# A change to a kernel

A Trainium2 kernel in raw Bass for eight cores. Each change is traced through the code before it is run; then its result is given, and at the end why.

## The inputs

From the reference program:

~~~python
D_MODEL = 1024
BATCH = 8
SEQ = 4096
DEPTH = 2
D_CONV = D_MODEL
CONV_WIDTH = 3
RET_HEADS = 4
RET_QK_DIM = 128
RET_V_DIM = 256
RET_QK = RET_HEADS * RET_QK_DIM
RET_V = RET_HEADS * RET_V_DIM
CHUNK = 128
ROPE_BASE = 10000.0
D_FF = 4 * D_MODEL
EPS = 1e-6
MAX_START = 1024
IN_SIZES = (D_CONV, D_CONV, D_CONV, RET_QK, RET_QK, RET_V, RET_V, D_MODEL, D_MODEL)
D_IN = 3 * D_CONV + 2 * RET_QK + 2 * RET_V + 2 * D_MODEL
def setup_inputs(seed: int = 0) -> dict:
    key = jax.random.key(seed)
    ks = jax.random.split(key, 14)
    f32 = jnp.float32
    def dense(k, fan_in, fan_out):
        return jax.random.normal(k, (DEPTH, fan_in, fan_out), f32) * (fan_in ** -0.5)
    def gain(k, shape):
        return 1.0 + 0.02 * jax.random.normal(k, shape, f32)
    x = jax.random.normal(ks[0], (BATCH, SEQ, D_MODEL), f32)
    start = jax.random.randint(ks[1], (BATCH, 1), 0, MAX_START, dtype=jnp.int32)
    positions = (start + jnp.arange(SEQ, dtype=jnp.int32)[None, :]).astype(jnp.int32)
    return {
        "x": x,
        "positions": positions,
        "norm_mix": gain(ks[2], (DEPTH, D_MODEL)),
        "w_in": dense(ks[3], D_MODEL, D_IN),
        "conv_w": jax.random.normal(ks[4], (DEPTH, CONV_WIDTH, D_CONV), f32) * (CONV_WIDTH ** -0.5),
        "w_conv_out": dense(ks[5], D_CONV, D_MODEL),
        "ret_norm": gain(ks[6], (DEPTH, RET_V)),
        "w_ret_out": dense(ks[7], RET_V, D_MODEL),
        "w_o": dense(ks[8], D_MODEL, D_MODEL),
        "norm_mlp": gain(ks[9], (DEPTH, D_MODEL)),
        "w_up": dense(ks[10], D_MODEL, D_FF),
        "w_down": dense(ks[11], D_FF, D_MODEL),
        "norm_final": gain(ks[12], (D_MODEL,)),
    }
~~~

## The kernel

This version passes the check below. Parts that the changes do not touch are left out, as marked.

~~~python
import numpy as np
from collections import deque
from contextlib import ExitStack
import concourse.bass as bass
import concourse.mybir as mybir
from concourse.bass_utils import run_bass_kernel_spmd
F32 = mybir.dt.float32
BF16 = mybir.dt.bfloat16
I32 = mybir.dt.int32
AF = mybir.ActivationFunctionType
ALU = mybir.AluOpType
PI = float(np.pi)
P = 128
T = 1024
TH = 512
G = 4
NCH = 8
D = 1024
L = 2
H = 4
EPS = 1e-6
NB = 7
NBLK = 38
O_CB, O_CC, O_CU, O_Q, O_K, O_V, O_G, O_GA, O_GB = 0, 1024, 2048, 3072, 3584, 4096, 5120, 6144, 7168
C_ID = 0
C_MASK = 128
C_DQ = 640
C_DK = 644
C_INVF = 648
C_MH = 712
NCONST = 716
GC = [float((1.0 - 2.0 ** (-5.0 - h)) ** 128.0) for h in range(4)]
PL = 48
P_NF = L * PL
NPAR = P_NF + 1024
B_CONV, B_PROJ, B_E, B_WO, B_MLP = 0, 6, 12, 20, 22
CONV = ("cc", "cu", "cb")
PROJ = ("q", "k", "v0", "v1", "g0", "g1")
MERGE = ("ga", "gb", "yc", "yr")
def layer_blocks():
# ... lines 41 to 46 left out
    for q in range(2):
        blocks += [("w_in", 0, O_GA + q * 512), ("w_in", 0, O_GB + q * 512),
                   ("w_conv_out", 0, q * 512), ("w_ret_out", 0, q * 512)]
    for cb in range(2):
        blocks.append(("w_o", 0, cb * 512))
    for hf in range(2):
        for j in range(4):
            blocks.append(("w_up", 0, (hf * 4 + j) * 512))
        for cb in range(2):
            for kg in range(2):
                blocks.append(("w_down", (hf * 16 + kg * 8) * 128, cb * 512))
    assert len(blocks) == NBLK
    return blocks
class Count:
    def __init__(self, sem):
        self.sem = sem
        self.n = 0
        self.at = {}
    def mark(self, event, by=1):
        self.n += by
        self.at[event] = self.n
class Banks:
    def __init__(self):
        self.order = deque(range(8))
        self.turns = [0] * 8
        self.at = {}
    def take(self, group):
        b = self.order.popleft()
        t = self.turns[b]
        self.turns[b] += 1
        self.at[group] = (b, t)
        self.order.append(b)
        return b, t
def beside_conv(p, l, c, part):
    s = []
    if p == 0:
        if part == "cb":
            if c == 0:
                s = [("presq", p, 1, 0), ("pre", p, 1, 0), ("presq", p, 1, 1), ("pre", p, 1, 1)]
            elif c < 3:
                s = [("tr", p, 1, c - 1), ("presq", p, 1, c + 1), ("pre", p, 1, c + 1)]
            else:
                s = [("tr", p, 1, 2), ("tr", p, 1, 3)]
    elif l == 0:
        if (c, part) == (0, "cc"):
            s = [("presq", p, 1, 2)]
        elif (c, part) == (0, "cb"):
            s = [("tr", p, 1, 1), ("pre", p, 1, 2)]
        elif (c, part) == (1, "cb"):
            s = [("tr", p, 1, 2)]
        elif (c, part) == (2, "cc"):
            s = [("presq", p, 1, 3)]
        elif (c, part) == (2, "cu"):
            s = [("pre", p, 1, 3)]
        elif (c, part) == (3, "cc"):
            s = [("tr", p, 1, 3)]
    elif (c, part) == (0, "cu"):
        s = [("tr", p, 1, 3)]
    return s
def pass_steps(it, l, ntiles):
    p = it * L + l
    last = p + 1 == ntiles * L
    s = []
    if p == 0:
        s += [("ldx", 0, a, g) for a in range(2) for g in range(G)]
        for g in range(G):
            s += [("presq", 0, 0, g), ("pre", 0, 0, g), ("tr", 0, 0, g)]
        s.append(("trig", 0))
    for q in range(2):
        for a in range(2):
            for c in range(4 * q, 4 * q + 4):
                for part in ("cc", "cu", "cb"):
                    s.append((part, p, a, c))
                    if (q, a) == (0, 0):
                        s += beside_conv(p, l, c, part)
    s.append(("st0", p))
    for n in range(NCH):
        s.append(("q", p, n))
        if n > 0:
            s.append(("S", p, n - 1))
        s += [("rot", p, n), ("k", p, n), ("v0", p, n), ("v1", p, n)]
        if n > 1:
            s.append(("E", p, n - 2))
        if n > 0:
            s += [("D", p, n - 1), ("O", p, n - 1), ("N", p, n - 1)]
        s.append(("g0", p, n))
        s.append(("T", p, n))
        if n > 0:
            s += [("M", p, n - 1), ("gate", p, n - 1)]
# ... lines 136 to 183 left out
def build(ntiles=4):
    S_TOK = ntiles * T
    nc = bass.Bass("TRN2", target_bir_lowering=False)
    x_d = nc.dram_tensor("x", [S_TOK, D], F32, kind="ExternalInput").ap()
    pos_d = nc.dram_tensor("pos", [P, S_TOK // P], I32, kind="ExternalInput").ap()
    cst_d = nc.dram_tensor("cst", [P, NCONST], F32, kind="ExternalInput").ap()
    par_d = nc.dram_tensor("par", [P, NPAR], F32, kind="ExternalInput").ap()
    wd = {
        "w_in": nc.dram_tensor("w_in", [L, D, 8192], F32, kind="ExternalInput").ap(),
        "w_conv_out": nc.dram_tensor("w_conv_out", [L, D, D], F32, kind="ExternalInput").ap(),
        "w_ret_out": nc.dram_tensor("w_ret_out", [L, D, D], F32, kind="ExternalInput").ap(),
        "w_o": nc.dram_tensor("w_o", [L, D, D], F32, kind="ExternalInput").ap(),
        "w_up": nc.dram_tensor("w_up", [L, D, 4096], F32, kind="ExternalInput").ap(),
        "w_down": nc.dram_tensor("w_down", [L, 4096, D], F32, kind="ExternalInput").ap(),
    }
    out_d = nc.dram_tensor("out", [S_TOK, D], F32, kind="ExternalOutput").ap()
    wbf_d = nc.dram_tensor("wbf", [L * NBLK * P, 4096], BF16).ap()
    LB = layer_blocks()
    NBF = L * NBLK
    NSTREAM = ntiles * L * NBLK
    steps = [s for it in range(ntiles) for l in range(L) for s in pass_steps(it, l, ntiles)]
    with ExitStack() as st:
        def sb(name, shape, dt):
            return st.enter_context(nc.sbuf_tensor("sb_" + name, shape, dt))
        def sem(name):
            return st.enter_context(nc.semaphore(name))
        cst = sb("cst", [P, NCONST], F32)
        par = sb("par", [P, NPAR], F32)
        ident = sb("ident", [P, P], BF16)
        x_sb = [sb("x%d" % a, [P, G, D], F32) for a in range(2)]
# ... lines 214 to 222 left out
        fin = [uni[:, g * 2048:(g + 1) * 2048].bitcast(F32) for g in range(G)]
# ... lines 224 to 243 left out
        rstd = sb("rstd", [P, 2, G], F32)
        ssq2 = sb("ssq2", [P, 2, G], F32)
        rstd2 = sb("rstd2", [P, 2, G], F32)
        ps = [st.enter_context(nc.psum_tensor("bk%d" % i, [P, 512], F32)) for i in range(8)]
# ... lines 248 to 252 left out
        bank = banks.at
        const_in = Count(sem("const_in"))
        param_in = Count(sem("param_in"))
        pos_in = Count(sem("pos_in"))
        x_in = [[Count(sem("x_in%d%d" % (a, g))) for g in range(G)] for a in range(2)]
        slot_full = [Count(sem("slot_full%d" % i)) for i in range(NB)]
        slot_cast = [Count(sem("slot_cast%d" % i)) for i in range(NB)]
        slot_kept = [Count(sem("slot_kept%d" % i)) for i in range(NB)]
        out_done = [Count(sem("out_done%d" % i)) for i in range(G)]
        setup_done = Count(sem("setup_done"))
        ssq_done = Count(sem("ssq_done"))
        ms_done = Count(sem("ms_done"))
        rstd_done = Count(sem("rstd_done"))
        xs_done = Count(sem("xs_done"))
        ssq2_done = Count(sem("ssq2_done"))
# ... lines 268 to 270 left out
        halo_in = Count(sem("halo_in"))
        halo_out = Count(sem("halo_out"))
        tap_done = Count(sem("tap_done"))
        q_scaled = Count(sem("q_scaled"))
        rot_mul = Count(sem("rot_mul"))
        rot_done = Count(sem("rot_done"))
        sig_done = Count(sem("sig_done"))
        v_part = Count(sem("v_part"))
        st_step = Count(sem("st_step"))
        stbf_done = Count(sem("stbf_done"))
        bn_step = Count(sem("bn_step"))
        gn_pow = Count(sem("gn_pow"))
        gn_done = Count(sem("gn_done"))
        nrm_done = Count(sem("nrm_done"))
        gated_done = Count(sem("gated_done"))
        merged_done = Count(sem("merged_done"))
        sqp_done = Count(sem("sqp_done"))
        sqv_done = Count(sem("sqv_done"))
        fin_act = Count(sem("fin_act"))
        fin_dve = Count(sem("fin_dve"))
        def is_cast(i):
            return i < NBF or (i < 2 * NBF and i % 2 == 1)
        def is_kept(i):
            return is_cast(i) and i // NBF == i % 2
        def evac(group):
            b, t = bank[group]
            return bank_free[b], t + 1
        def made(group):
            b, t = bank[group]
            return bank_full[b], t + 1
        def landed(i):
            k = slot_cast[i % NB] if i in slot_cast[i % NB].at else slot_full[i % NB]
            return k.sem, k.at[i]
        last_use = {}
        tm_read = [None, None]
        up_order = [(a, blk * 4 + j) for a, blk in ((0, 0), (0, 1), (1, 0), (1, 1), (0, 2), (0, 3), (1, 2), (1, 3))
                    for j in range(4)]
        up_place = {aj: r for r, aj in enumerate(up_order)}
        conv_place = {(a, c): c // 4 * 8 + a * 4 + c % 4 for a in range(2) for c in range(8)}
        conv_order = {i: ac for ac, i in conv_place.items()}
        def tensor_program():
            pe = nc.tensor
            fresh = set()
            def weights(i, group):
                if i not in fresh:
                    fresh.add(i)
                    pe.wait_ge(*landed(i))
                last_use[i] = group
                return wring[i % NB]
            def by_feature(group, w, quarter, src, first=None, second=None):
                b, t = banks.take(group)
                if t:
                    pe.wait_ge(bank_free[b], t)
                for kc in range(8):
                    if kc == 0 and first is not None:
                        pe.wait_ge(*first)
                    if kc == 4 and second is not None:
                        pe.wait_ge(*second)
                    ins = pe.matmul(ps[b][:, :], lhsT=w[:, kc * 512 + quarter * P: kc * 512 + (quarter + 1) * P],
                                    rhs=src[:, kc, :], start=(kc == 0), stop=(kc == 7))
                ins.then_inc(bank_full[b], 1)
            def by_token(group, ws, src, g):
                b, t = banks.take(group)
                if t:
                    pe.wait_ge(bank_free[b], t)
                n = 8 * len(ws)
                for i in range(n):
                    ins = pe.matmul(ps[b][:, :], lhsT=src[:, i, g * P:(g + 1) * P],
                                    rhs=ws[i // 8][:, (i % 8) * 512:(i % 8 + 1) * 512], start=(i == 0), stop=(i == n - 1))
                ins.then_inc(bank_full[b], 1)
            def to_features(group, src, half):
                b, t = banks.take(group)
                if t:
                    pe.wait_ge(bank_free[b], t)
                tp = ps[b][:].bitcast(BF16)
                for j in range(4):
                    c = half * 4 + j
                    ins = pe.transpose(out=tp[:, j * P:(j + 1) * P], in_=src[:, c * P:(c + 1) * P], identity=ident[:])
                ins.then_inc(bank_full[b], 1)
            for s in steps:
                kind = s[0]
                if kind in ("tr", "tr2"):
                    p, a, g = s[1:]
                    if s == ("tr", 0, 0, 0):
                        pe.wait_ge(setup_done.sem, setup_done.at["ident"])
                    pe.wait_ge(xs_done.sem, xs_done.at[("raw" if kind == "tr2" else "pre", p, a, g)])
                    for half in range(2):
                        to_features((kind, p, a, g, half), tm[g % 2], half)
                    tm_read[g % 2] = (kind, p, a, g, 1)
                elif kind in CONV:
                    p, a, c = s[1:]
                    w = weights(p * NBLK + B_CONV + c // 4 * 3 + CONV.index(kind), s)
                    if c == 0 and kind == "cc":
                        by_feature(s, w, c % 4, hT[a], evac(("tr", p, a, 3, 0)), evac(("tr", p, a, 3, 1)))
                    else:
                        by_feature(s, w, c % 4, hT[a])
                elif kind in PROJ:
                    p, n = s[1:]
                    w = weights(p * NBLK + B_PROJ + PROJ.index(kind), s)
                    by_token(s, [w], hT[n // G], n % G)
                elif kind == "T":
                    p, n = s[1:]
                    b, t = banks.take(s)
                    if t:
                        pe.wait_ge(bank_free[b], t)
                    pe.wait_ge(rot_done.sem, rot_done.at[("k", p, n)])
                    tp = ps[b][:].bitcast(BF16)
                    for h in range(H):
# ... lines 379 to 461 left out
        def scalar_program():
            act = nc.scalar
            for s in steps:
                kind = s[0]
                if kind == "trig":
                    it = s[1]
                    yield
                    act.wait_ge(ang_step.sem, ang_step.at[(it, "clamped")])
                    if it > 0:
                        act.wait_ge(*evac(("k", it * L - 1, NCH - 1)))
                    act.activation(out=sinb[:].rearrange("p g i -> p (g i)"), in_=scr[3][:], func=AF.Sin).then_inc(trig_done.sem, 1)
                    trig_done.mark((it, "sin"))
                    act.activation(out=cosb[:].rearrange("p g i -> p (g i)"), in_=scr[4][:], func=AF.Sin).then_inc(trig_done.sem, 1)
                    trig_done.mark((it, "cos"))
                elif kind in ("presq", "finsq"):
                    t_, a, g = s[1:]
                    if kind == "presq" and t_ % L == 0:
                        act.wait_ge(x_in[a][g].sem, x_in[a][g].at[t_ // L])
                    else:
                        pp = t_ * L + L - 1 if kind == "finsq" else t_ - 1
                        act.wait_ge(*evac(("down", pp, 1, a, g, 1)))
                    if ssq_done.n:
                        act.wait_ge(ssq_done.sem, ssq_done.n)
                    if ssq2_done.n:
                        act.wait_ge(ssq2_done.sem, ssq2_done.n)
                    act.activation(out=junk[:], in_=x_sb[a][:, g, :], func=AF.Square, accum_out=ssq[:, a, g:g + 1]).then_inc(
                        ssq_done.sem, 1)
                    ssq_done.mark(s)
                elif kind == "pre":
                    t_, a, g = s[1:]
                    act.wait_ge(rstd_done.sem, rstd_done.at[("presq", t_, a, g)])
                    if tm_read[g % 2] is not None:
                        act.wait_ge(*made(tm_read[g % 2]))
                    act.activation(out=tm[g % 2][:], in_=x_sb[a][:, g, :], func=AF.Copy, scale=rstd[:, a, g:g + 1]).then_inc(
                        xs_done.sem, 1)
                    xs_done.mark(s)
                elif kind == "final":
                    it, a, g = s[1:]
                    act.wait_ge(rstd_done.sem, rstd_done.at[("finsq", it, a, g)])
                    if out_done[g].n:
                        act.wait_ge(out_done[g].sem, out_done[g].n)
                    act.activation(out=fin[g], in_=x_sb[a][:, g, :], func=AF.Copy, scale=rstd[:, a, g:g + 1]).then_inc(
                        fin_act.sem, 1)
                    fin_act.mark(s)
                elif kind == "raw":
                    p, a, g = s[1:]
                    act.wait_ge(*evac(("wo", p, a, g, 1)))
                    act.wait_ge(*made(tm_read[g % 2]))
                    act.activation(out=tm[g % 2][:], in_=x_sb[a][:, g, :], func=AF.Copy).then_inc(xs_done.sem, 1)
                    xs_done.mark(s)
                elif kind == "sq2":
                    p, a, g = s[1:]
                    act.wait_ge(ssq_done.sem, ssq_done.n)
                    if ssq2_done.n:
                        act.wait_ge(ssq2_done.sem, ssq2_done.n)
                    act.activation(out=junk[:], in_=x_sb[a][:, g, :], func=AF.Square, accum_out=ssq2[:, a, g:g + 1]).then_inc(
                        ssq2_done.sem, 1)
                    ssq2_done.mark((p, a, g))
                elif kind == "cc":
                    p, a, c = s[1:]
                    i = conv_place[(a, c)]
                    b, t = bank[s]
                    act.wait_ge(bank_full[b], t + 1)
                    if i >= 2:
                        act.wait_ge(*evac(("cu", p) + conv_order[i - 2]))
                    elif p == 0:
                        act.wait_ge(trig_done.sem, trig_done.at[(0, "cos")])
                    act.activation(out=scr[i % 2][:], in_=ps[b][:, :], func=AF.Copy).then_inc(bank_free[b], 1)
                elif kind == "q":
                    p, n = s[1:]
                    b, t = bank[s]
                    act.wait_ge(bank_full[b], t + 1)
                    if rot_mul.n:
                        act.wait_ge(rot_mul.sem, rot_mul.n)
                    for h in range(H):
                        ins = act.activation(out=q32[:, h * P:(h + 1) * P], in_=ps[b][:, h * P:(h + 1) * P], func=AF.Copy,
                                             scale=cst[:, C_DQ + h:C_DQ + h + 1])
                        if h < H - 1:
# ... lines 540 to 558 left out
                elif kind in ("g0", "g1"):
# ... lines 560 to 563 left out
                    if n > 0:
                        act.wait_ge(*evac((kind, p, n - 1)))
                    act.activation(out=scr[i][:], in_=ps[b][:, :], func=AF.Sigmoid).then_inc(sig_done.sem, 1)
                    sig_done.mark(s)
                elif kind == "T":
                    p, n = s[1:]
                    b, t = bank[s]
                    act.wait_ge(bank_full[b], t + 1)
                    act.activation(out=qkT[n % 2], in_=ps[b][:].bitcast(BF16)[:, 0:1024], func=AF.Copy).then_inc(bank_free[b], 1)
                elif kind == "st0":
                    p = s[1]
# ... lines 575 to 579 left out
                    else:
                        act.wait_ge(setup_done.sem, setup_done.at["states"])
                    act.activation(out=stbf[0][:], in_=st32[p % L][:].rearrange("p h v -> p (h v)"), func=AF.Copy).then_inc(
                        stbf_done.sem, 1)
                    stbf_done.mark((p, 0))
                elif kind == "D":
                    p, n = s[1:]
                    if n < NCH - 1:
# ... lines 588 to 591 left out
                        act.activation(out=stbf[(n + 1) % 2][:], in_=st32[p % L][:].rearrange("p h v -> p (h v)"),
                                       func=AF.Copy).then_inc(stbf_done.sem, 1)
                        stbf_done.mark((p, n + 1))
                elif kind == "M":
# ... lines 596 to 608 left out
                elif kind in ("ga", "gb"):
# ... lines 610 to 615 left out
                    elif n == 2:
                        act.wait_ge(*evac(("g0" if kind == "ga" else "g1", p, NCH - 1)))
                    else:
                        act.wait_ge(rot_done.sem, rot_done.at[("rot" if n == 0 else "k", p, NCH - 1)])
                    i = 2 * (n % 3) + (kind == "gb")
                    act.activation(out=scr[i][:], in_=ps[b][:, :], func=AF.Sigmoid).then_inc(bank_free[b], 1)
                elif kind == "up":
                    p, hf, a, j = s[1:]
# ... lines 624 to 629 left out
                    elif r == 0 and hf == 1 and (p // L + 1, "cos") in trig_done.at and p % L == L - 1:
                        act.wait_ge(trig_done.sem, trig_done.at[(p // L + 1, "cos")])
                    act.activation(out=scr[r % 6][:], in_=ps[b][:, :], func=AF.Relu).then_inc(bank_free[b], 1)
                yield
        def vector_program():
# ... lines 635 to 648 left out
            for s in steps:
                kind = s[0]
                if kind == "trig":
# ... lines 652 to 659 left out
                    dve.tensor_tensor(out=angf[:].rearrange("p (g i) -> p g i", g=NCH),
                                      in0=posf[:, it * NCH:(it + 1) * NCH].unsqueeze(2).to_broadcast([P, NCH, 64]),
                                      in1=cst[:, C_INVF:C_INVF + 64].unsqueeze(1).to_broadcast([P, NCH, 64]),
                                      op=ALU.mult).then_inc(ang_step.sem, 1)
                    ang_step.mark((it, "angle"))
                    dve.wait_ge(ang_step.sem, ang_step.at[(it, "angle")])
                    dve.tensor_scalar(out=angk, in0=angf[:], scalar1=1.0 / (2 * PI), scalar2=None, op0=ALU.mult).then_inc(ang_step.sem, 1)
                    ang_step.mark((it, "turns"))
                    dve.wait_ge(ang_step.sem, ang_step.at[(it, "turns")])
                    dve.tensor_copy(out=angm[:], in_=angk).then_inc(ang_step.sem, 1)
                    ang_step.mark((it, "float"))
                    dve.wait_ge(ang_step.sem, ang_step.at[(it, "float")])
                    dve.scalar_tensor_tensor(out=sin_a[:], in0=angm[:], scalar=-2 * PI, in1=angf[:], op0=ALU.mult, op1=ALU.add).then_inc(
                        ang_step.sem, 1)
                    ang_step.mark((it, "rest"))
                    dve.wait_ge(ang_step.sem, ang_step.at[(it, "rest")])
                    dve.tensor_scalar(out=angm[:], in0=sin_a[:], scalar1=PI, scalar2=-2 * PI, op0=ALU.is_gt, op1=ALU.mult).then_inc(
                        ang_step.sem, 1)
                    ang_step.mark((it, "over"))
                    dve.wait_ge(ang_step.sem, ang_step.at[(it, "over")])
                    dve.tensor_tensor(out=sin_a[:], in0=sin_a[:], in1=angm[:], op=ALU.add).then_inc(ang_step.sem, 1)
                    ang_step.mark((it, "sin"))
                    dve.wait_ge(ang_step.sem, ang_step.at[(it, "sin")])
                    dve.tensor_scalar(out=cos_a[:], in0=sin_a[:], scalar1=0.5 * PI, scalar2=None, op0=ALU.add).then_inc(
                        ang_step.sem, 1)
                    ang_step.mark((it, "shifted"))
                    dve.wait_ge(ang_step.sem, ang_step.at[(it, "shifted")])
                    dve.tensor_scalar(out=angm[:], in0=cos_a[:], scalar1=PI, scalar2=-2 * PI, op0=ALU.is_gt, op1=ALU.mult).then_inc(
                        ang_step.sem, 1)
                    ang_step.mark((it, "over2"))
                    dve.wait_ge(ang_step.sem, ang_step.at[(it, "over2")])
                    dve.tensor_tensor(out=cos_a[:], in0=cos_a[:], in1=angm[:], op=ALU.add).then_inc(ang_step.sem, 1)
                    ang_step.mark((it, "cos"))
                    dve.wait_ge(ang_step.sem, ang_step.at[(it, "cos")])
                    dve.tensor_scalar(out=sin_a[:], in0=sin_a[:], scalar1=-PI, scalar2=PI, op0=ALU.max, op1=ALU.min).then_inc(ang_step.sem, 1)
                    ang_step.mark((it, "sin_clamped"))
                    dve.tensor_scalar(out=cos_a[:], in0=cos_a[:], scalar1=-PI, scalar2=PI, op0=ALU.max, op1=ALU.min).then_inc(ang_step.sem, 1)
                    ang_step.mark((it, "clamped"))
                elif kind == "final":
                    g = s[3]
                    dve.wait_ge(fin_act.sem, fin_act.at[s])
                    dve.tensor_tensor(out=fin[g], in0=fin[g], in1=par[:, P_NF:P_NF + D], op=ALU.mult).then_inc(fin_dve.sem, 1)
                    fin_dve.mark(s)
                elif kind in ("tr", "tr2", "E"):
                    if kind == "E":
                        p, n = s[1:]
                        a, g = divmod(n, G)
                        gain, dst, group = p % L * PL + 8, hid[a][:, 8:16, :], ("E", p, n)
                    else:
                        p, a, g = s[1:]
                        gain, dst, group = p % L * PL + (0 if kind == "tr" else 16), hT[a], s
                    for half in range(2):
                        b, t = bank[group + (half,)]
                        dve.wait_ge(bank_full[b], t + 1)
                        dve.tensor_tensor(
                            out=dst[:, half * 4:half * 4 + 4, g * P:(g + 1) * P],
                            in0=ps[b][:].bitcast(BF16)[:, 0:512].rearrange("p (j t) -> p j t", j=4),
                            in1=par[:, gain + half * 4:gain + half * 4 + 4].unsqueeze(2).to_broadcast([P, 4, P]),
                            op=ALU.mult).then_inc(bank_free[b], 1)
                elif kind == "cu":
                    p, a, c = s[1:]
                    i = conv_place[(a, c)]
# ... lines 722 to 724 left out
                    w = p % L * PL + 24 + c * 3
                    b, t = bank[s]
                    dve.wait_ge(bank_full[b], t + 1)
                    dve.wait_ge(*evac(("cc", p, a, c)))
                    if n >= 2:
                        dve.wait_ge(halo_out.sem, n - 1)
                    dve.tensor_tensor(out=z[:, 2:TH + 2], in0=ps[b][:, :], in1=scr[i % 2][:], op=ALU.mult).then_inc(bank_free[b], 1)
                    dve.wait_ge(bank_free[b], t + 1)
                    if i >= 2:
                        dve.wait_ge(*evac(("cb", p) + conv_order[i - 2]))
                    dve.tensor_scalar(out=acc[:], in0=z[:, 2:TH + 2], scalar1=par[:, w + 2:w + 3], scalar2=None, op0=ALU.mult).then_inc(
                        tap_done.sem, 1)
                    tap_done.mark((n, 2))
                    dve.wait_ge(tap_done.sem, tap_done.at[(n, 2)])
                    dve.wait_ge(halo_in.sem, n + 1)
                    dve.scalar_tensor_tensor(out=acc[:], in0=z[:, 1:TH + 1], scalar=par[:, w + 1:w + 2], in1=acc[:],
                                             op0=ALU.mult, op1=ALU.add).then_inc(tap_done.sem, 1)
                    tap_done.mark((n, 1))
                    dve.wait_ge(tap_done.sem, tap_done.at[(n, 1)])
                    dve.scalar_tensor_tensor(out=acc[:], in0=z[:, 0:TH], scalar=par[:, w:w + 1], in1=acc[:],
                                             op0=ALU.mult, op1=ALU.add).then_inc(tap_done.sem, 1)
                    tap_done.mark((n, 0))
                elif kind == "cb":
# ... lines 748 to 751 left out
                    dve.wait_ge(tap_done.sem, tap_done.at[(p * 16 + i, 0)])
                    dve.tensor_tensor(out=hid[a][:, c, :], in0=ps[b][:, :], in1=scr[2 + i % 2][:], op=ALU.mult).then_inc(bank_free[b], 1)
                elif kind in ("rot", "k"):
                    p, n = s[1:]
                    if kind == "rot":
                        i, src = 0, q32
                        dve.wait_ge(*evac(("q", p, n)))
                        if n == 0:
                            dve.wait_ge(*evac(("cb", p, 1, 7)))
                            dve.wait_ge(trig_done.sem, trig_done.at[(p // L, "cos")])
                    else:
# ... lines 763 to 782 left out
                elif kind in ("g0", "g1"):
# ... lines 784 to 792 left out
                    dve.tensor_tensor(out=gg_bf[n % 2][:, gb * 512:(gb + 1) * 512], in0=ps[b][:, :], in1=scr[4 + gb][:],
                                      op=ALU.mult).then_inc(bank_free[b], 1)
                elif kind == "S":
                    p, n = s[1:]
                    b, t = bank[s]
                    dve.wait_ge(bank_full[b], t + 1)
                    dve.tensor_tensor(out=sT[n % 2][:], in0=ps[b][:, :], in1=maskT, op=ALU.mult).then_inc(bank_free[b], 1)
                elif kind == "D":
                    p, n = s[1:]
# ... lines 802 to 814 left out
                elif kind == "N":
# ... lines 816 to 822 left out
                    if nrm_done.n >= 2 * 2:
                        dve.wait_ge(*evac(("O", p, n - 2, 1) if n >= 2 else ("O", p - 1, NCH - 2 + n, 1)))
                    for h in range(H):
                        dve.wait_ge(bn_step.sem, bn_step.at[(p, n, "stats", h)])
# ... lines 827 to 830 left out
                    bn_step.mark((p, n, "var"))
                    dve.tensor_scalar(out=gn_b[k2][:], in0=mv[:, :, 0], scalar1=-1.0, scalar2=None, op0=ALU.mult).then_inc(bn_step.sem, 1)
                    bn_step.mark((p, n, "mean"))
                elif kind in ("yc", "yr"):
# ... lines 835 to 837 left out
                    dve.wait_ge(bank_full[b], t + 1)
                    dve.wait_ge(*evac(("ga" if kind == "yc" else "gb", p, a, c)))
                    dve.tensor_tensor(out=scr[i][:], in0=ps[b][:, :], in1=scr[i][:], op=ALU.mult).then_inc(bank_free[b], 1)
                elif kind == "wo":
                    p, a, g, cb = s[1:]
# ... lines 843 to 846 left out
                elif kind == "up":
                    p, hf, a, j = s[1:]
                    r = up_place[(a, j)]
                    if r % 2 == 1:
                        dve.wait_ge(*evac(s))
                        dve.tensor_tensor(out=hid[a][:, j, :], in0=scr[r % 6][:], in1=scr[r % 6][:], op=ALU.mult).then_inc(
                            sqv_done.sem, 1)
                        sqv_done.mark((p, hf, a, j))
                elif kind == "down":
                    p, hf, a, g, cb = s[1:]
                    b, t = bank[s]
                    xa = x_sb[a][:, g, cb * 512:(cb + 1) * 512]
                    dve.wait_ge(bank_full[b], t + 1)
                    if hf == 0 and cb == 0 and g == 0:
                        dve.wait_ge(ssq2_done.sem, ssq2_done.at[(p, a, G - 1)])
                        dve.tensor_scalar(out=rstd2[:, a, :], in0=ssq2[:, a, :], scalar1=1.0 / D, scalar2=EPS, op0=ALU.mult,
                                          op1=ALU.add).then_inc(rstd2_done.sem, 1)
                        rstd2_done.mark((p, a, "ms"))
# ... lines 865 to 868 left out
                    if hf == 1:
                        dve.wait_ge(*evac(("down", p, 0, a, g, cb)))
                    dve.scalar_tensor_tensor(out=xa, in0=ps[b][:, :], scalar=rstd2[:, a, g:g + 1], in1=xa,
                                             op0=ALU.mult, op1=ALU.add).then_inc(bank_free[b], 1)
                yield
        def gpsimd_program():
            pool = nc.gpsimd
            def load_cast(i):
                slot = slot_cast[i % NB]
                kept = slot_kept[i % NB]
                if i >= NB:
                    pool.wait_ge(*made(last_use[i - NB]))
                    pool.wait_ge(*landed(i - NB))
                    if is_kept(i - NB):
                        pool.wait_ge(kept.sem, kept.at[i - NB])
                l, j = divmod(i % NBF, NBLK)
                name, row0, col0 = LB[j]
                pool.dma_start(out=wring[i % NB][:].rearrange("p (kc c) -> p kc c", kc=8),
                               in_=wd[name][l, row0:row0 + 8 * P, col0:col0 + 512].rearrange("(kc p) c -> p kc c", p=P)).then_inc(
                    slot.sem, 16)
                slot.mark(i, 16)
            for i in range(NB):
                load_cast(i)
            yield
            for m, s in enumerate(steps):
                kind = s[0]
                for i in released.get(m, ()):
                    if is_cast(i + NB):
                        load_cast(i + NB)
                if kind in ("presq", "finsq"):
                    a, g = s[2:]
                    pool.wait_ge(ssq_done.sem, ssq_done.at[s])
                    pool.tensor_scalar(out=rstd[:, a, g:g + 1], in0=ssq[:, a, g:g + 1], scalar1=1.0 / D, scalar2=EPS,
                                       op0=ALU.mult, op1=ALU.add).then_inc(ms_done.sem, 1)
                    ms_done.mark(s)
                    pool.wait_ge(ms_done.sem, ms_done.at[s])
                    pool.tensor_tensor(out=rstd[:, a, g:g + 1], in0=rstd[:, a, g:g + 1], in1=mhalf, op=ALU.pow).then_inc(
                        rstd_done.sem, 1)
                    rstd_done.mark(s)
                elif kind == "cu":
                    p, a, c = s[1:]
                    i = conv_place[(a, c)]
# ... lines 911 to 920 left out
                    pool.tensor_copy(out=z[:, 0:2], in_=halo[:, p % L, c, :]).then_inc(halo_in.sem, 1)
                    pool.wait_ge(*evac(("cu", p, a, c)))
                    pool.wait_ge(halo_in.sem, n + 1)
                    pool.tensor_copy(out=halo[:, p % L, c, :], in_=z[:, TH:TH + 2]).then_inc(halo_out.sem, 1)
# ... lines 925 to 944 left out
                elif kind == "N":
# ... lines 946 to 951 left out
                    pool.wait_ge(gn_pow.sem, gn_pow.at[(p, n)])
                    pool.tensor_tensor(out=gn_b[n % 2][:], in0=gn_b[n % 2][:], in1=gn_r[n % 2][:], op=ALU.mult).then_inc(gn_done.sem, 1)
                    gn_done.mark((p, n))
                elif kind == "gate":
# ... lines 956 to 960 left out
                    if tm_read[n % 2] is not None:
                        pool.wait_ge(*made(tm_read[n % 2]))
                    pool.tensor_tensor(out=tm[n % 2][:], in0=on32[:], in1=gg_bf[n % 2], op=ALU.mult).then_inc(gated_done.sem, 1)
                    gated_done.mark((p, n))
                elif kind == "yr":
# ... lines 966 to 971 left out
                elif kind == "up":
                    p, hf, a, j = s[1:]
                    r = up_place[(a, j)]
                    if r % 2 == 0:
                        pool.wait_ge(*evac(s))
                        pool.tensor_tensor(out=hid[a][:, j, :], in0=scr[r % 6][:], in1=scr[r % 6][:], op=ALU.mult).then_inc(
                            sqp_done.sem, 1)
                        sqp_done.mark((p, hf, a, j))
                yield
        def sync_program():
            sp = nc.sync
            def load(i):
                slot = slot_full[i % NB]
                sid = i % NBF
                first = sid + sid % 2 * NBF
                kept = slot_kept[first % NB]
                sp.wait_ge(kept.sem, kept.at[first])
                sp.wait_ge(*made(last_use[i - NB]))
                sp.wait_ge(*landed(i - NB))
                if i - NB in slot_kept[i % NB].at:
                    sp.wait_ge(slot_kept[i % NB].sem, slot_kept[i % NB].at[i - NB])
                sp.dma_start(out=wring[i % NB][:], in_=wbf_d[sid * P:(sid + 1) * P, :]).then_inc(slot.sem, 16)
                slot.mark(i, 16)
            def keep(i):
                kept = slot_kept[i % NB]
                sp.wait_ge(*landed(i))
                if kept.n:
                    sp.wait_ge(kept.sem, kept.n)
                sid = i % NBF
                sp.dma_start(out=wbf_d[sid * P:(sid + 1) * P, :], in_=wring[i % NB][:]).then_inc(kept.sem, 16)
                kept.mark(i, 16)
            sp.dma_start(out=cst[:], in_=cst_d).then_inc(const_in.sem, 16)
            const_in.mark(0, 16)
            sp.dma_start(out=posi[:], in_=pos_d).then_inc(pos_in.sem, 16)
            pos_in.mark(0, 16)
            sp.dma_start(out=par[:], in_=par_d).then_inc(param_in.sem, 16)
            param_in.mark(0, 16)
            yield
            for m, s in enumerate(steps):
                kind = s[0]
                if kind == "ldx":
                    it, a, g = s[1:]
                    if it > 0:
                        sp.wait_ge(fin_act.sem, fin_act.at[("final", it - 1, a, g)])
                    r0 = it * T + (a * G + g) * P
                    sp.dma_start(out=x_sb[a][:, g, :], in_=x_d[r0:r0 + P, :]).then_inc(x_in[a][g].sem, 16)
                    x_in[a][g].mark(it, 16)
                    if s == ("ldx", 0, 1, G - 1):
                        for i in range(0, NB, 2):
                            keep(i)
                elif kind == "final":
                    it, a, g = s[1:]
                    r0 = it * T + (a * G + g) * P
                    sp.wait_ge(fin_dve.sem, fin_dve.at[s])
                    sp.dma_start(out=out_d[r0:r0 + P, :], in_=fin[g]).then_inc(out_done[g].sem, 16)
                    out_done[g].mark(s, 16)
                for i in released.get(m, ()):
                    if is_kept(i + NB):
                        keep(i + NB)
                    elif i + NB < NSTREAM and not is_cast(i + NB):
                        load(i + NB)
                yield
            for done in out_done + slot_kept + slot_cast + slot_full:
                if done.n:
                    sp.wait_ge(done.sem, done.n)
        released = {}
        for m, s in enumerate(steps):
            if s[0] in CONV and s[2] == 1 and s[3] % 4 == 3:
                released[m] = [s[1] * NBLK + B_CONV + s[3] // 4 * 3 + CONV.index(s[0])]
            elif s[0] in PROJ and s[2] == NCH - 1:
                released[m] = [s[1] * NBLK + B_PROJ + PROJ.index(s[0])]
            elif s[0] in MERGE and s[2] == 1 and s[3] % 4 == 3:
                released[m] = [s[1] * NBLK + B_E + s[3] // 4 * 4 + MERGE.index(s[0])]
            elif s[0] == "wo" and s[2:4] == (1, G - 1):
                released[m] = [s[1] * NBLK + B_WO + s[4]]
            elif s[0] == "up" and s[3] == 1 and s[4] % 4 == 3:
                released[m] = [s[1] * NBLK + B_MLP + s[2] * 8 + s[4] // 4]
            elif s[0] == "down" and s[3:5] == (1, G - 1):
                i = s[1] * NBLK + B_MLP + s[2] * 8 + 4 + s[5] * 2
                released[m] = [i, i + 1]
# ... lines 1052 to 1080 left out
def make_params(norm_mix, conv_w, ret_norm, norm_mlp, norm_final):
    p = np.zeros((P, NPAR), np.float32)
    for l in range(L):
        o = l * PL
        p[:, o + 0:o + 8] = np.asarray(norm_mix[l]).reshape(8, P).T
        p[:, o + 8:o + 16] = np.asarray(ret_norm[l]).reshape(8, P).T
        p[:, o + 16:o + 24] = np.asarray(norm_mlp[l]).reshape(8, P).T
        p[:, o + 24:o + 48] = np.asarray(conv_w[l]).reshape(3, 8, P).transpose(2, 1, 0).reshape(P, 24)
    p[:, P_NF:P_NF + D] = np.asarray(norm_final)[None, :]
    return p
_NC_CACHE = {}
def kernel(x, positions, norm_mix, w_in, conv_w, w_conv_out, ret_norm, w_ret_out, w_o, norm_mlp, w_up, w_down, norm_final):
    x = np.asarray(x, np.float32)
    B, S_, _ = x.shape
# ... lines 1095 to 1100 left out
    par = make_params(norm_mix, conv_w, ret_norm, norm_mlp, norm_final)
# ... lines 1102 to 1117 left out
~~~

## The check

Each version is built for the chip and then run in the instruction-level simulator with its race detector on. The run must end, and the outputs must be finite and agree with the reference within bounds. A version can fail by a data race, a semaphore race, a deadlock, NaN or inf, wrong values, a read of memory that it has not written, or a refusal by the build. The simulator fills memory that was never written with NaN and refuses most reads of bytes that still belong to an earlier tile.

## Change 1, to the kernel above

~~~diff
--- before.py
+++ after.py
@@ -80,13 +80,12 @@
 def beside_conv(p, l, c, part):
     s = []
     if p == 0:
-        if part == "cb":
-            if c == 0:
-                s = [("presq", p, 1, 0), ("pre", p, 1, 0), ("presq", p, 1, 1), ("pre", p, 1, 1)]
-            elif c < 3:
-                s = [("tr", p, 1, c - 1), ("presq", p, 1, c + 1), ("pre", p, 1, c + 1)]
-            else:
-                s = [("tr", p, 1, 2), ("tr", p, 1, 3)]
+        if (c, part) == (3, "cc"):
+            s = [("presq", p, 1, 0), ("pre", p, 1, 0), ("presq", p, 1, 1), ("pre", p, 1, 1)]
+        elif (c, part) == (3, "cu"):
+            s = [("tr", p, 1, 0), ("presq", p, 1, 2), ("pre", p, 1, 2), ("tr", p, 1, 1), ("presq", p, 1, 3), ("pre", p, 1, 3)]
+        elif (c, part) == (3, "cb"):
+            s = [("tr", p, 1, 2), ("tr", p, 1, 3)]
     elif l == 0:
         if (c, part) == (0, "cc"):
             s = [("presq", p, 1, 2)]
@@ -114,6 +113,8 @@
         s.append(("trig", 0))
     for q in range(2):
         for a in range(2):
+            if p == 0 and (q, a) == (0, 0):
+                s += [("ahead", part, 0, 0, c) for part in ("cc", "cu") for c in range(4)]
             for c in range(4 * q, 4 * q + 4):
                 for part in ("cc", "cu", "cb"):
                     s.append((part, p, a, c))
@@ -286,8 +287,7 @@
         merged_done = Count(sem("merged_done"))
         sqp_done = Count(sem("sqp_done"))
         sqv_done = Count(sem("sqv_done"))
-        fin_act = Count(sem("fin_act"))
-        fin_dve = Count(sem("fin_dve"))
+        fin_done = Count(sem("fin_done"))
         def is_cast(i):
             return i < NBF or (i < 2 * NBF and i % 2 == 1)
         def is_kept(i):
@@ -357,7 +357,12 @@
                     for half in range(2):
                         to_features((kind, p, a, g, half), tm[g % 2], half)
                     tm_read[g % 2] = (kind, p, a, g, 1)
-                elif kind in CONV:
+                elif kind in CONV and s in bank:
+                    pass
+                elif kind in CONV or kind == "ahead":
+                    if kind == "ahead":
+                        s = s[1:]
+                        kind = s[0]
                     p, a, c = s[1:]
                     w = weights(p * NBLK + B_CONV + c // 4 * 3 + CONV.index(kind), s)
                     if c == 0 and kind == "cc":
@@ -495,14 +500,6 @@
                     act.activation(out=tm[g % 2][:], in_=x_sb[a][:, g, :], func=AF.Copy, scale=rstd[:, a, g:g + 1]).then_inc(
                         xs_done.sem, 1)
                     xs_done.mark(s)
-                elif kind == "final":
-                    it, a, g = s[1:]
-                    act.wait_ge(rstd_done.sem, rstd_done.at[("finsq", it, a, g)])
-                    if out_done[g].n:
-                        act.wait_ge(out_done[g].sem, out_done[g].n)
-                    act.activation(out=fin[g], in_=x_sb[a][:, g, :], func=AF.Copy, scale=rstd[:, a, g:g + 1]).then_inc(
-                        fin_act.sem, 1)
-                    fin_act.mark(s)
                 elif kind == "raw":
                     p, a, g = s[1:]
                     act.wait_ge(*evac(("wo", p, a, g, 1)))
@@ -696,10 +693,13 @@
                     dve.tensor_scalar(out=cos_a[:], in0=cos_a[:], scalar1=-PI, scalar2=PI, op0=ALU.max, op1=ALU.min).then_inc(ang_step.sem, 1)
                     ang_step.mark((it, "clamped"))
                 elif kind == "final":
-                    g = s[3]
-                    dve.wait_ge(fin_act.sem, fin_act.at[s])
-                    dve.tensor_tensor(out=fin[g], in0=fin[g], in1=par[:, P_NF:P_NF + D], op=ALU.mult).then_inc(fin_dve.sem, 1)
-                    fin_dve.mark(s)
+                    it, a, g = s[1:]
+                    dve.wait_ge(rstd_done.sem, rstd_done.at[("finsq", it, a, g)])
+                    if out_done[g].n:
+                        dve.wait_ge(out_done[g].sem, out_done[g].n)
+                    dve.scalar_tensor_tensor(out=fin[g], in0=x_sb[a][:, g, :], scalar=rstd[:, a, g:g + 1],
+                                             in1=par[:, P_NF:P_NF + D], op0=ALU.mult, op1=ALU.mult).then_inc(fin_done.sem, 1)
+                    fin_done.mark(s)
                 elif kind in ("tr", "tr2", "E"):
                     if kind == "E":
                         p, n = s[1:]
@@ -887,9 +887,13 @@
                                in_=wd[name][l, row0:row0 + 8 * P, col0:col0 + 512].rearrange("(kc p) c -> p kc c", p=P)).then_inc(
                     slot.sem, 16)
                 slot.mark(i, 16)
-            for i in range(NB):
+            load_cast(0)
+            yield
+            for i in range(1, NB):
+                if i == 1:
+                    for g in range(G):
+                        pool.wait_ge(x_in[0][g].sem, 16)
                 load_cast(i)
-            yield
             for m, s in enumerate(steps):
                 kind = s[0]
                 for i in released.get(m, ()):
@@ -1012,7 +1016,9 @@
                 if kind == "ldx":
                     it, a, g = s[1:]
                     if it > 0:
-                        sp.wait_ge(fin_act.sem, fin_act.at[("final", it - 1, a, g)])
+                        sp.wait_ge(fin_done.sem, fin_done.at[("final", it - 1, a, g)])
+                    elif a == 1 and g == 0:
+                        sp.wait_ge(*landed(2))
                     r0 = it * T + (a * G + g) * P
                     sp.dma_start(out=x_sb[a][:, g, :], in_=x_d[r0:r0 + P, :]).then_inc(x_in[a][g].sem, 16)
                     x_in[a][g].mark(it, 16)
@@ -1022,7 +1028,7 @@
                 elif kind == "final":
                     it, a, g = s[1:]
                     r0 = it * T + (a * G + g) * P
-                    sp.wait_ge(fin_dve.sem, fin_dve.at[s])
+                    sp.wait_ge(fin_done.sem, fin_done.at[s])
                     sp.dma_start(out=out_d[r0:r0 + P, :], in_=fin[g]).then_inc(out_done[g].sem, 16)
                     out_done[g].mark(s, 16)
                 for i in released.get(m, ()):
~~~

### Trace

1. Hunks in order.
- `beside_conv`, p == 0: the `presq`/`pre`/`tr` steps of half a=1 move to c == 3. Touches `tm`, PSUM turns, `ssq`, `rstd`.
- `pass_steps`: eight `("ahead", part, 0, 0, c)` steps before the first conv loop.
- Semaphores: `fin_act`, `fin_dve` become `fin_done`.
- `tensor_program`: `ahead` issues cc/cu groups; the ordinary step is skipped if `s in bank`.
- `scalar_program`: `final` removed, with its waits on `rstd_done` and `out_done[g]`.
- `vector_program`: `final` is one `scalar_tensor_tensor` from `x_sb`, `rstd`, `par` into `fin[g]`.
- `gpsimd_program`: one cast load, yield, wait on four `x_in[0][g]`, then loads 1 to 6.
- `sync_program`: `ldx` waits `fin_done`; `ldx(0,1,0)` waits `landed(2)`; the output DMA waits `fin_done`.

2. Banks by hand. `tr(0,0,0..3)` takes two banks each: 0 to 7, turn 0. Ahead cc c=0..3 takes banks 0..3 at turn 1, and cu c=0..3 takes 4..7 at turn 1. Each waits `bank_free[b] >= 1`, raised by VectorE at the `tr` steps already listed. The first group also waits on both halves of `tr(0,0,3)`; VectorE evacuates g=0..2 earlier in its strict FIFO. hT[0] is complete before use.

3. Can all eight banks held at once lock PE? `cb` c=0 takes bank 0, turn 2, and waits `bank_free[0] >= 2`, which is ScalarE's copy of cc c=0. That copy needs only the full bank and `trig_done` "cos". `cb` c=1 takes bank 1 and needs cc c=1, which has the same wait. `cb` c=2 takes bank 2; cc c=2 has i=2 and waits `evac(("cu", 0, 0, 0))`. VectorE's cu c=0 needs cc c=0, the full bank 4 and the halo, none of which needs a later PE group. cu c=2 needs `evac` of cb c=0, which PE has issued before it needs anything from cu c=2. No cycle here.

4. The moved steps. PE after cb c=2: `tr(1,0)` takes banks 3 and 4 (waits cc c=3 and cu c=0), `tr(1,1)` takes 5 and 6 (cu c=1, c=2), `cb` c=3 takes 7 (cu c=3), `tr(1,2)` takes 0 and 1 (cb c=0, c=1), `tr(1,3)` takes 2 and 3 (cb c=2, then the first half of `tr(1,0)`). VectorE's order is cu3, tr(1,0), tr(1,1), cb3, tr(1,2), tr(1,3). Every PE bank wait names an evacuation that stands earlier in VectorE's or ScalarE's list. The next cc, a=1, c=0, takes bank 4 after the second half of `tr(1,0)` and waits on both halves of `tr(1,3)`.

5. Does ScalarE stall in a ring at c == 3? Its order is cc3, presq(1,0), pre(1,0), presq(1,1), pre(1,1), presq(1,2), pre(1,2). cc3 needs cu c=1, ahead of it. `pre(1,2)` overwrites `tm[0]`; at that point `tm_read[0]` is `tr(1,0)`, because that step precedes it, so it waits `made` of half 1. PE reaches `tr(1,0)` after cb2 with cc3 and cu0 evacuated. `pre(1,3)` likewise follows `tr(1,1)`. `pre(1,0)` and `pre(1,1)` wait on `tr(0,0,2)` and `tr(0,0,3)`. The two `tm` slots are guarded.

6. GpSimd meets presq(1,0), presq(1,1) before cu3. VectorE's cu3 waits `halo_in`, hence on ScalarE's squares, hence on `x_in[1][0..1]`. Those loads depend on `landed(2)` alone beyond SP's order. Lines 911 to 920 are left out; the printed halo waits concern cu evacuation and `halo_in`, whose order is not altered.

7. Start of the load chain: is there a ring between GpSimd and SP? GpSimd issues load 0, then waits `x_in[0][g] >= 16`. SP issues constants and `ldx(0,0,0..3)` with no new wait, then waits `landed(2)`, issued by GpSimd after the x wait. x half 0, loads 1 to 6, x half 1: a chain, not a ring. `keep(i)` comes afterwards.

8. Build-time keys: does `landed(2)` find its mark? Load 2 is now marked on GpSimd's second resumption. The `ldx(0,1,0)` step is index 4; the driver (lines 1052 to 1080) is left out, but the existing `.at` lookups need programs kept in step, so resumption two comes first. PE's first `landed(1)` comes in the ahead cu steps, later still. The literal 16 needs no mark.

9. Semaphore races. `slot_cast[2]` is raised next by load 9, which waits `kept.at[2]`; `keep(2)` is issued by SP after the new wait. `x_in[0][g]` rises again only at `ldx(1,0,g)`, behind `fin_done`, far behind GpSimd's wait by way of `rstd`. Full multiples of 16 with one DMA in flight satisfy the Trainium skill's DMA page.

10. `last_use` and slots: ahead sets entries 0 and 1; the a=1 steps overwrite them before `released` at `(.., a=1, c=3)`. `bank` keys contain p, so the skip affects only the eight groups. In the ahead branch both `s` and `kind` are rebound before `CONV.index(kind)`. Other programs match no branch for "ahead" in the printed lines and yield.

11. New `final` operands: `fin[g]` fp32 [P,1024], `x_sb[a][:, g, :]` fp32, `par[:, P_NF:P_NF + D]`, scalar `rstd[:, a, g:g + 1]` fp32 [P,1]. All are SBUF and start at partition 0, so the Vector page's warning on inputs in different quadrants does not apply. x·rstd·gain is the same product.

12. Is `x_sb` visible to VectorE, its own writer? The page says a same-engine read after write needs a semaphore. `rstd_done` of finsq follows ScalarE's square, which waited `evac(("down", pp, 1, a, g, 1))`; the chain returns to VectorE as a wait.

13. WAR on `rstd`: formerly ScalarE both read it and made the next square. Now VectorE reads it while GpSimd rewrites it at the next `presq`. That presq waits `ssq_done`, from a square that waits `x_in[a][g]`, from a DMA that waits `fin_done` of this very `final`. Closed. `x_sb` is protected by the same `fin_done` wait.

14. `fin[g]` lies in `uni`, whose other views are left out. Before the first write, VectorE waits the same `rstd_done` as ScalarE did, and ScalarE's earlier accesses precede its finsq. For a=1 the `out_done[g]` wait went along with the write. Afterwards any ScalarE writer of `uni` already had to follow the output DMA, and that DMA follows `fin_done`, so VectorE's write is covered too.

15. VectorE blocked in `final` waits for finsq and an earlier output DMA, both from earlier steps. No ring appears. Whether a left-out line still names `fin_act` cannot be read; nothing printed does.

16. Weighing: no fault found. The riskiest access is VectorE's read of `rstd` against GpSimd's rewrite, closed by `sp.wait_ge(fin_done.sem, ...)`; next is the eight-bank lead, closed by the evacuation order in steps 3 and 4. The forecast is that the version passes.

Verdict before the run: it passes the check (chance of passing: 88 in 100).

### Result

The version passed the check.

## Why change 1 passed

A near version deadlocked:

~~~text
DeadlockException: Deadlock detected!
simulate(): machine quiescent with 5 timeline(s) still parked — deadlock:
  Core 0: ACT waits for PE, PE waits for ACT.
  Core 0: ACT is stuck at I-375 (EventSemaphore, just before kernel.py:501): bank_full3 (Sem103) is 2 and must be >= 3. PE I-362 (Matmult, kernel.py:349) would add 1, but comes 9 instructions after I-353, where PE is stuck; 365 more instructions would add to it.
  Core 0: PE is stuck at I-353 (EventSemaphore, just before kernel.py:349): bank_free2 (Sem110) is 1 and must be >= 2. ACT I-379 (Activation, kernel.py:527) would add 1, but comes 4 instructions after I-375, where ACT is stuck; 366 more instructions would add to it.
[cut]
~~~

From that version to this one:

~~~diff
--- before.py
+++ after.py
@@ -81,11 +81,10 @@
     s = []
     if p == 0:
-        if part == "cb":
-            if c == 0:
-                s = [("presq", p, 1, 0), ("pre", p, 1, 0), ("presq", p, 1, 1), ("pre", p, 1, 1)]
-            elif c < 3:
-                s = [("tr", p, 1, c - 1), ("presq", p, 1, c + 1), ("pre", p, 1, c + 1)]
-            else:
-                s = [("tr", p, 1, 2), ("tr", p, 1, 3)]
+        if (c, part) == (3, "cc"):
+            s = [("presq", p, 1, 0), ("pre", p, 1, 0), ("presq", p, 1, 1), ("pre", p, 1, 1)]
+        elif (c, part) == (3, "cu"):
+            s = [("tr", p, 1, 0), ("presq", p, 1, 2), ("pre", p, 1, 2), ("tr", p, 1, 1), ("presq", p, 1, 3), ("pre", p, 1, 3)]
+        elif (c, part) == (3, "cb"):
+            s = [("tr", p, 1, 2), ("tr", p, 1, 3)]
     elif l == 0:
         if (c, part) == (0, "cc"):
~~~

`("ahead", part, 0, 0, c)` fills all eight banks: cc c=0..3 hold 0 to 3, cu c=0..3 hold 4 to 7. Nothing that ScalarE does before its cc copies may then need a PE group that waits for those copies. The branch `elif (c, part) == (3, "cu")` keeps this: `tr(1,0)` then takes banks 3 and 4, and `pre(1,2)` stands after cc c=2 and c=3 in ScalarE's order.

In the near version the `c < 3` branch puts these steps behind `cb` c=1. `cb` c=0 and c=1 have taken banks 0 and 1, so `tr(1,0)` takes 2 and 3. Its first half needs `bank_free2` >= 2, the second count being the cc c=2 copy. ScalarE meets `pre(1,2)` before that copy and waits on `made(tm_read[0])`, the second half of `tr(1,0)`, which is `bank_full3` >= 3. The message shows both: PE at I-353 with 1 of 2, needing I-379; ACT at I-375 with 2 of 3, needing I-362.

The kernel before the change survives the old placement because no group ran ahead: cc c=2 was not yet holding a bank. The rule, from the code and the message: an engine's wait must not need work that waits for an entry later in its own list.

The trace in hindsight. Step 5 decides: it sets `pre(1,2)` against `tr(1,0)` and finds "cc3 and cu0 evacuated", the condition that the near version lacks. Step 4's bank list recounts: 3 and 4, 5 and 6, 7, 0 and 1, 2 and 3. Steps 3 and 4 alone do not exclude the ring, since it also needs the `tm` wait. Step 16 ranks the `rstd` rewrite above this ring, though the near version's failure lay in the ring. Step 8 rests on the left-out driver, step 6 partly on left-out GpSimd lines, and step 14's "already had to follow the output DMA" on views of `uni` that are not printed. The pass settles these for the simulator, as well as the doubt about a leftover `fin_act`; it says nothing of a chip.

To carry over. When PE groups are issued early enough to hold every PSUM bank, list again the banks of the groups behind them. Then check that no evacuating engine waits, before its own copies, for a group that waits for those copies.
